# A change to a kernel

A Trainium2 kernel in Tile. Each change is traced through the code before it is run; then its result is given, and at the end why.

## The reference

~~~python
import math
import jax, jax.numpy as jnp
from jax import lax
import numpy as np
D_MODEL = 1024
BATCH = 1
SEQ = 512
DEPTH = 1
HEAD_DIM = 64
SWA_HEADS = 8
SWA_KV_HEADS = 2
SWA_GROUP = SWA_HEADS // SWA_KV_HEADS
WINDOW = 128
DIFF_HEADS = 4
DIFF_VDIM = 2 * HEAD_DIM
BLOCK = 128
D_FF = 2816
CONV_WIDTH = 3
RMS_EPS = 1e-6
NEG_INF = -1e30
SWA_Q = SWA_HEADS * HEAD_DIM
SWA_KV = SWA_KV_HEADS * HEAD_DIM
DIFF_QK = DIFF_HEADS * 2 * HEAD_DIM
DIFF_V = DIFF_HEADS * DIFF_VDIM
IN_COLS = SWA_Q + 2 * SWA_KV + 2 * DIFF_QK + DIFF_V + 2 * D_MODEL
kernel_name = "hybrid_swa_sink_diffattn_alibi_convffn_adaln"
def _rmsnorm(x, g):
    xf = x.astype(jnp.float32)
    y = xf * lax.rsqrt(jnp.mean(xf * xf, axis=-1, keepdims=True) + RMS_EPS)
    return (y * g.astype(jnp.float32)).astype(x.dtype)
def _alibi_slopes(n):
    return jnp.array([2.0 ** (-8.0 * (i + 1) / n) for i in range(n)], dtype=jnp.float32)
def _sliding_window_attention(q, k, v, sinks, slopes):
    b, s, _, d = q.shape
    nb = s // BLOCK
    qb = q.reshape(b, nb, BLOCK, SWA_KV_HEADS, SWA_GROUP, d)
    def with_prev(t):
        tb = t.reshape(b, nb, BLOCK, SWA_KV_HEADS, d)
        prev = jnp.concatenate([jnp.zeros_like(tb[:, :1]), tb[:, :-1]], axis=1)
        return jnp.concatenate([prev, tb], axis=2)
    kb, vb = with_prev(k), with_prev(v)
    scores = jnp.einsum('bnqkgd,bnskd->bnkgqs', qb, kb).astype(jnp.float32) * (d ** -0.5)
    qi = jnp.arange(BLOCK)[:, None]
    kj = jnp.arange(2 * BLOCK)[None, :]
    delta = qi + BLOCK - kj
    key_pos = jnp.arange(nb)[:, None, None] * BLOCK - BLOCK + kj[None]
    valid = (delta >= 0) & (delta < WINDOW) & (key_pos >= 0)
    bias = -slopes[:, :, None, None] * delta.astype(jnp.float32)
    scores = jnp.where(valid[None, :, None, None], scores + bias, NEG_INF)
    sink = jnp.broadcast_to(sinks.astype(jnp.float32).reshape(SWA_KV_HEADS, SWA_GROUP, 1, 1),
                            scores.shape[:-1] + (1,))
    probs = jax.nn.softmax(jnp.concatenate([scores, sink], axis=-1), axis=-1)[..., :-1]
    out = jnp.einsum('bnkgqs,bnskd->bnqkgd', probs.astype(v.dtype), vb)
    return out.reshape(b, s, SWA_HEADS * d)
def _diff_attention(q, k, v, lam, lam_init, subln_g, slopes):
    b, s = q.shape[:2]
    nb = s // BLOCK
    qb = jnp.moveaxis(q.reshape(b, nb, BLOCK, DIFF_HEADS, 2, HEAD_DIM), 1, 0)
    key_pos = jnp.arange(s)
    scale = HEAD_DIM ** -0.5
    def block_fn(args):
        qblk, n = args
        scores = jnp.einsum('bqhmd,bshmd->bhmqs', qblk, k).astype(jnp.float32) * scale
        q_pos = n * BLOCK + jnp.arange(BLOCK)
        delta = q_pos[:, None] - key_pos[None, :]
        scores = scores - slopes[:, None, None, None] * delta.astype(jnp.float32)
        scores = jnp.where(delta >= 0, scores, NEG_INF)
        p = jax.nn.softmax(scores, axis=-1)
        a = p[:, :, 0] - lam * p[:, :, 1]
        return jnp.einsum('bhqs,bshe->bqhe', a.astype(v.dtype), v)
    out = lax.map(block_fn, (qb, jnp.arange(nb)))
    out = jnp.moveaxis(out, 0, 1).reshape(b, s, DIFF_HEADS, DIFF_VDIM)
    out = _rmsnorm(out, subln_g) * (1.0 - lam_init)
    return out.reshape(b, s, DIFF_V)
def _conv_ffn(h, w_up, conv_w, conv_b, w_down):
    u = h @ w_up
    a, g = jnp.split(u, 2, axis=-1)
    s = a.shape[1]
    ap = jnp.pad(a, ((0, 0), (CONV_WIDTH - 1, 0), (0, 0)))
    a = ap[:, 0:s] * conv_w[0] + ap[:, 1:s + 1] * conv_w[1] + ap[:, 2:s + 2] * conv_w[2] + conv_b
    return (jax.nn.gelu(a, approximate=False) * g) @ w_down
def setup_inputs(seed: int = 0) -> dict:
    key = jax.random.key(seed)
    ks = jax.random.split(key, 20)
    nrm = lambda k, shape, s: jax.random.normal(k, shape, jnp.float32) * s
    D = D_MODEL
    return {
        "x": nrm(ks[0], (BATCH, SEQ, D), 1.0),
        "c": nrm(ks[1], (BATCH, D), 1.0),
        "w_ada": nrm(ks[2], (DEPTH, D, 6 * D), 0.5 * D ** -0.5),
        "b_ada": nrm(ks[3], (DEPTH, 6 * D), 0.02),
        "norm1_g": 1.0 + nrm(ks[4], (DEPTH, D), 0.02),
        "w_in": nrm(ks[5], (DEPTH, D, IN_COLS), D ** -0.5),
        "swa_sinks": nrm(ks[6], (DEPTH, SWA_HEADS), 1.0),
        "diff_lambda": nrm(ks[7], (DEPTH, 4, HEAD_DIM), 0.1),
        "diff_subln_g": 1.0 + nrm(ks[8], (DEPTH, DIFF_VDIM), 0.02),
        "w_branch_swa": nrm(ks[9], (DEPTH, SWA_Q, D), SWA_Q ** -0.5),
        "w_branch_diff": nrm(ks[10], (DEPTH, DIFF_V, D), DIFF_V ** -0.5),
        "w_out": nrm(ks[11], (DEPTH, D, D), D ** -0.5),
        "norm2_g": 1.0 + nrm(ks[12], (DEPTH, D), 0.02),
        "w_up": nrm(ks[13], (DEPTH, D, 2 * D_FF), D ** -0.5),
        "conv_w": nrm(ks[14], (DEPTH, CONV_WIDTH, D_FF), CONV_WIDTH ** -0.5),
        "conv_b": nrm(ks[15], (DEPTH, D_FF), 0.02),
        "w_down": nrm(ks[16], (DEPTH, D_FF, D), D_FF ** -0.5),
        "final_g": 1.0 + nrm(ks[17], (D,), 0.02),
    }
def reference(x, c, w_ada, b_ada, norm1_g, w_in, swa_sinks, diff_lambda, diff_subln_g,
              w_branch_swa, w_branch_diff, w_out, norm2_g, w_up, conv_w, conv_b, w_down, final_g):
    b, s, _ = x.shape
    sizes = [SWA_Q, SWA_KV, SWA_KV, DIFF_QK, DIFF_QK, DIFF_V, D_MODEL, D_MODEL]
    points = [int(p) for p in np.cumsum(sizes)[:-1]]
    slopes_swa = _alibi_slopes(SWA_HEADS).reshape(SWA_KV_HEADS, SWA_GROUP)
    slopes_diff = _alibi_slopes(DIFF_HEADS)
    cs = jax.nn.silu(c)
    for l in range(DEPTH):
        mod = cs @ w_ada[l] + b_ada[l]
        shift1, scale1, gate1, shift2, scale2, gate2 = [m[:, None, :] for m in jnp.split(mod, 6, axis=-1)]
        h = _rmsnorm(x, norm1_g[l]) * (1.0 + scale1) + shift1
        proj = h @ w_in[l]
        qa, ka, va, qd, kd, vd, ga, gd = jnp.split(proj, points, axis=-1)
        out_a = _sliding_window_attention(
            qa.reshape(b, s, SWA_HEADS, HEAD_DIM),
            ka.reshape(b, s, SWA_KV_HEADS, HEAD_DIM),
            va.reshape(b, s, SWA_KV_HEADS, HEAD_DIM),
            swa_sinks[l], slopes_swa)
        lam_init = 0.8 - 0.6 * math.exp(-0.3 * l)
        lp = diff_lambda[l].astype(jnp.float32)
        lam = jnp.exp(jnp.sum(lp[0] * lp[1])) - jnp.exp(jnp.sum(lp[2] * lp[3])) + lam_init
        out_d = _diff_attention(
            qd.reshape(b, s, DIFF_HEADS, 2, HEAD_DIM),
            kd.reshape(b, s, DIFF_HEADS, 2, HEAD_DIM),
            vd.reshape(b, s, DIFF_HEADS, DIFF_VDIM),
            lam, lam_init, diff_subln_g[l], slopes_diff)
        merged = (jax.nn.sigmoid(ga) * (out_a @ w_branch_swa[l])
                  + jax.nn.sigmoid(gd) * (out_d @ w_branch_diff[l]))
        x = x + gate1 * (merged @ w_out[l])
        h2 = _rmsnorm(x, norm2_g[l]) * (1.0 + scale2) + shift2
        x = x + gate2 * _conv_ffn(h2, w_up[l], conv_w[l], conv_b[l], w_down[l])
    return _rmsnorm(x, final_g)
_drawn_inputs = setup_inputs
def setup_inputs(seed=0):
    import zlib
    import numpy as np
    out = dict(_drawn_inputs(seed))
    spreads = {}
    factors = {'norm1_g': 8.0,
     'swa_sinks': 100.505,
     'diff_lambda': 3.973,
     'diff_subln_g': 27.309,
     'norm2_g': 8.0,
     'conv_b': 22.233,
     'final_g': 24.826}
    for name, (base, spread) in spreads.items():
        noise = np.random.default_rng([zlib.crc32(name.encode()), seed]).standard_normal(out[name].shape)
        drawn = base * np.exp(spread * noise) if base else spread * noise
        out[name] = __import__('jax').numpy.asarray(drawn.astype(out[name].dtype))
    for name, factor in factors.items():
        out[name] = (out[name] * factor).astype(out[name].dtype)
    return out
~~~

## The kernel

This version passes the check below. Parts that the changes do not touch are left out, as marked.

~~~python
from contextlib import ExitStack
import concourse.bass as bass
import concourse.tile as tile
from concourse import mybir
from concourse.masks import make_identity
from concourse._compat import with_exitstack
F32 = mybir.dt.float32
F32R = mybir.dt.float32r
AF = mybir.ActivationFunctionType
ALU = mybir.AluOpType
PSUM = bass.MemoryType.PSUM
P = 128
D = 1024
S = 512
KT = D // P
NT = S // P
DFF = 2816
FT = DFF // P
EPS = 1e-6
NEG = -1e30
LAM_INIT = 0.2
SWA_PAIRS = 4
DIFF_HEADS = 4
# ... lines 24 to 35 stand in the diff
@with_exitstack
def kernel_body(
    ctx: ExitStack,
    tc: tile.TileContext,
# ... lines 40 to 45 stand in the diff
    swa_sinks: bass.AP,
    diff_lambda: bass.AP,
    w_branch_swa: bass.AP,
    w_branch_diff: bass.AP,
    w_out: bass.AP,
    w_up: bass.AP,
    w_down: bass.AP,
    final_g: bass.AP,
    out: bass.AP,
):
# ... lines 56 to 58 left out
    def pool(name, bufs=1, space=None, stack=ctx):
        kw = {} if space is None else {"space": space}
        return stack.enter_context(tc.tile_pool(name=name, bufs=bufs, reuse_waits="tile", **kw))
    cpool = pool("const")
# ... lines 63 to 65 left out
    def bank(tag, bufs, shape, name, dt=F32):
# ... lines 67 to 71 left out
    def tbank(name, shape=(P, S)):
        return bank("t", 2, list(shape), name)
# ... lines 74 to 82 left out
    def split(hi, lo, src):
        nc.scalar.copy(hi, src)
        nc.vector.tensor_sub(lo, src, hi.bitcast(F32))
# ... lines 86 to 92 left out
                nc.tensor.matmul(o, lhs[a], rhs[b], start=start, stop=stop)
    ident = cpool.tile([P, P], F32, name="ident")
    make_identity(nc, ident)
    ones = cpool.tile([P, P], F32, name="ones")
    nc.gpsimd.memset(ones, 1.0)
    warm = cpool.tile([P, 1], F32, name="warm")
    nc.vector.memset(warm, 0.0)
# ... lines 100 to 107 stand in the diff
    blate, n1g, n2g = cols[:, 24:56], cols[:, 56:64], cols[:, 64:72]
    cv, sublnc = cols[:, 72:160], cols[:, 160:161]
    sink = cpool.tile([P, 8], F32, name="sink")
    lamv = cpool.tile([P, 4, 64], F32, name="lamv")
    def rstd_start(ssq, n, d, wpool, plus=None):
        ms = wpool.tile([P, n], F32, tag="rs_a", bufs=3, name="ms")
        if plus is None:
            nc.vector.tensor_scalar(ms, ssq, 1.0 / d, EPS, ALU.mult, ALU.add)
        else:
            nc.vector.scalar_tensor_tensor(ms, ssq, 1.0 / d, plus, ALU.mult, ALU.add)
        r0 = wpool.tile([P, n], F32, tag="rs_c", bufs=3, name="r0")
        nc.gpsimd.tensor_tensor(r0, ms, mhalf[:, :n], ALU.pow)
        return ms, r0
    def rstd_end(dst, ms, r0, n, wpool):
        t = wpool.tile([P, n], F32, tag="rs_b", bufs=3, name="rt")
        if n == 1:
            nc.vector.scalar_tensor_tensor(t, r0, r0, ms, ALU.mult, ALU.mult)
        else:
            nc.vector.tensor_mul(t, r0, r0)
            nc.vector.tensor_mul(t, t, ms)
        nc.vector.scalar_tensor_tensor(dst, t, -3.0, r0, ALU.add, ALU.mult)
    def rstd_m2(dst, ssq, n, d, wpool, plus=None):
        rstd_end(dst, *rstd_start(ssq, n, d, wpool, plus), n, wpool)
# ... lines 131 to 134 left out
    hTh, hTl = parts_of("h"), parts_of("l")
    p1 = ExitStack()
    pp = pool("p1", stack=p1)
    xT = big.tile([P, KT // 2, 2 * S], F32, tag="qa", name="xT")
    adaw, w0, wts = {}, {}, {}
    def load_ada(k):
        if k % 4 < 2:
            adaw[k] = big.tile([P, 2, D], F32, tag=("outh", "outl")[k % 4], name=f"adaw{k}")
# ... lines 143 to 149 stand in the diff
    def x_of(k):
# ... lines 151 to 158 stand in the diff
        load_w0(k)
    nc.sync.dma_start(sink, swa_sinks[0].partition_broadcast(P))
    nc.sync.dma_start(
        lamv.rearrange("p a b -> p (a b)"), diff_lambda[0].rearrange("a b -> (a b)").partition_broadcast(P)
    )
    acc = [sbank("aka"), sbank("aqa0"), sbank("aqa1"), fbank("av0"), fbank("av1"), vbank("ava"), tbank("av2"), tbank("av3")]
    FEATURES = {0: 0, 5: 1, 1: 2, 2: 3}
    TOKENS = {3: 0, 4: 1, 6: 2, 7: 3}
    man = ExitStack()
    man.enter_context(tc.manual_schedule(engines={nc.vector.engine, nc.scalar.engine, nc.tensor.engine, nc.gpsimd.engine}))
# ... lines 169 to 175 stand in the diff
    nc.vector.reciprocal(cs, cs)
    nc.vector.tensor_mul(cs, cs, ccol)
    csb = big.tile([P, D], F32, tag="row", name="csb")
    for hf in range(2):
        for k in range(4):
# ... lines 181 to 243 stand in the diff
        w, h = ((0, 0), (1, 0), (0, 1))[p]
        start, stop = k == 0 and p == 0, k == KT - 1 and p == 2
        ht = (hTh, hTl)[h][k]
        if i in FEATURES:
            c = FEATURES[i] * P
            nc.tensor.matmul(acc[i], wts[k][w][:, c : c + P], ht, start=start, stop=stop)
        else:
            t = TOKENS[i] * P
# ... lines 252 to 258 stand in the diff
                product(k, i, 0)
        elif part == 1:
# ... lines 261 to 268 stand in the diff
    for k in range(KT):
        n = k + 1
        mm_k(k, 0)
        if n < KT:
            split_hi(n)
# ... lines 274 to 281 stand in the diff
            h_low(n)
        mm_k(k, 2)
    qsc = cpool.tile([P, 4], F32, name="qsc")
    for i in range(4):
        nc.gpsimd.memset(qsc[0:64, i : i + 1], 2.0 ** (i - 2))
        nc.gpsimd.memset(qsc[64:128, i : i + 1], 2.0 ** (i + 2))
    dsw = cpool.tile([P, 256], F32, name="dsw")
# ... lines 289 to 291 left out
    ddf = cpool.tile([P, 512], F32, name="ddf")
# ... lines 293 to 298 left out
    at = ExitStack()
# ... lines 300 to 303 left out
    def evac(hi, lo, src, scale=None):
        if scale is None:
            nc.scalar.copy(hi, src)
            nc.vector.tensor_sub(lo, src, hi.bitcast(F32))
        else:
            nc.scalar.activation(hi, src, AF.Copy, scale=scale)
            nc.vector.scalar_tensor_tensor(lo, src, scale, hi.bitcast(F32), ALU.mult, ALU.subtract)
    def evac_q(i):
        evac(qa[:, i, 0], qa[:, i, 1], acc6[i], qsc[:, i : i + 1])
    evac(ka[:, 0], ka[:, 1], acc[0])
    evac(qa[:, 0, 0], qa[:, 0, 1], acc[1], qsc[:, 0:1])
    vv = [big.tile([P, DIFF_HEADS, S], F32R, tag=f"vv{g}", name=f"vv{g}") for g in "hl"]
    vaT = big.tile([P, S], F32, tag="sq2", name="vaT")
    def keep_v(i):
        t = TOKENS[i] * P
        evac(*(v[:, :, t : t + P] for v in vv), acc[i].rearrange("p (h d) -> p h d", d=P))
    keep_v(3)
    evac(qa[:, 1, 0], qa[:, 1, 1], acc[2], qsc[:, 1:2])
    keep_v(4)
    nc.scalar.copy(vaT, acc[5])
    keep_v(6)
    keep_v(7)
    def turn_va():
        pv = tbank("pva")
        for t in range(NT):
            nc.tensor.transpose(pv[:, t * P : (t + 1) * P], vaT[:, t * P : (t + 1) * P], ident)
        pv3 = pv.rearrange("p (t d) -> p t d", t=NT)
        for a, cc in ((0, 0), (64, 192)):
            evac(va[:, 0, :, cc : cc + 64], va[:, 1, :, cc : cc + 64], pv3[:, :, a : a + 64])
    with tc.issue_after(tiles[KT - 1, 0].ins):
        nsink = cpool.tile([P, 8], F32, name="nsink")
        nc.vector.tensor_scalar_mul(nsink, sink, -1.0)
    def load_tile(n, name):
        r = raw_tile([P, KT, P], name)
        nc.sync.dma_start(r, w_tiles[n])
        return split_pair(r, [P, KT, P], name)
    man = ExitStack()
    man.enter_context(tc.manual_schedule(engines={nc.tensor.engine}))
    units, loaded, later = [], [], []
    current, tick = [], [0]
    def prefetch(most=2):
        while units and len(loaded) < most:
            load, run = units.pop(0)
            loaded.append((load(), run))
    def fill(n):
        for _ in range(n):
            if not current:
                prefetch(2 if tick[0] else 1)
                if loaded:
                    wts, run = loaded.pop(0)
                    current.append(run(wts))
                    if tick[0]:
                        prefetch()
            if tick[0] in (2, 7):
                prefetch(1 if tick[0] == 2 else 2)
            if current:
                try:
                    next(current[0])
                except StopIteration:
                    current.clear()
# ... lines 364 to 369 left out
            if tick[0] >= ADA_START and tick[0] % ADA_EVERY == 0:
                next(ada, None)
    def after(n, fn):
        later.append([n, fn])
    def steps(o, wts, rhs, nk, k0=0, cl=slice(0, P)):
# ... lines 375 to 379 left out
    hT = (hTh, hTl)
    class Pair:
        pass
    def swa_scores(i, n0):
        if n0 == 0:
            c = pairs[i] = Pair()
            c.mx, c.nm, c.lsum, c.es = (
                ap.tile([P, 2, NT], F32, tag=t, bufs=2, name=f"{t}{i}") for t in ("mx", "nm", "lsum", "es")
            )
            c.sb = [ap.tile([P, 2, P], F32, tag="st0", bufs=2, name=f"st{i}_0")]
            c.sb += [ap.tile([P, 2, 256], F32, tag="st", bufs=ST, name=f"st{i}_{n}") for n in range(1, NT)]
# ... lines 391 to 393 left out
        for n in (n0, n0 + 1):
            w = P if n == 0 else 2 * P
            k0 = max(0, n - 1) * P
            qs, ks = slice(n * P, (n + 1) * P), slice(k0, k0 + w)
# ... lines 398 to 413 left out
    def swa_softmax(i):
        with tc.high_priority(offset=HP):
            c = pairs[i]
            for j in range(2):
# ... lines 418 to 420 left out
                nc.scalar.activation(c.es[:, j], c.nm[:, j], AF.Exp, bias=sink[:, h : h + 1])
                for n in range(NT):
                    w = P if n == 0 else 2 * P
                    nc.scalar.activation(
                        c.sb[n][:, j, :w], c.sb[n][:, j, :w], AF.Exp, bias=c.nm[:, j, n : n + 1], scale=slope,
# ... lines 426 to 429 left out
                for n in range(NT):
                    w = P if n == 0 else 2 * P
                    nc.vector.tensor_scalar_mul(c.sb[n][:, j, :w], c.sb[n][:, j, :w], c.lsum[:, j, n : n + 1])
    def swa_transpose(i, j):
# ... lines 434 to 436 left out
        for b in range(2):
            wb = 512 if b == 0 else 384
            tp = tbank(f"tp{i}_{j}_{b}")
            for m in range(wb // P):
                kb, n = 2 * b + m // 2, 2 * b + m // 2 + m % 2
                off = (kb - max(0, n - 1)) * P
                nc.tensor.transpose(tp[:, m * P : (m + 1) * P], c.sb[n][:, j, off : off + P], ident)
# ... lines 444 to 446 left out
    def swa_values(i):
        o = vbank(f"oa{i}")
        for j in range(2):
            ph, pl = pairs[i].pT[j]
            vs = slice(P * j, P * j + P)
# ... lines 452 to 461 left out
    def add_q(i):
        def q(wts):
            o = fbank(f"pqa{i}")
            yield from steps(o, wts, hT, KT)
            evac(qa[:, i, 0], qa[:, i, 1], o, qsc[:, i : i + 1])
        units.append((lambda: load_tile(TILE_QA + i, f"wqa{i}"), q))
    def add_head(h):
        def q(wts):
            t = heads[h] = ap.tile([P, 4, S], F32R, tag="qk", bufs=2, name=f"qk{h}")
            o = fbank(f"pq{h}")
            yield from steps(o, wts, hT, KT)
            evac(t[:, 0], t[:, 1], o, 2.0 ** (2 * h - 1))
        def k(wts):
            t = heads[h]
            o = fbank(f"pk{h}")
            yield from steps(o, wts, hT, KT)
            evac(t[:, 2], t[:, 3], o)
        for run, n in ((q, TILE_QD), (k, TILE_KD)):
            units.append((lambda n=n: load_tile(n + h, f"w{n}_{h}"), run))
    AW = 384
    def diff_scores(*ss):
        ops = []
        for s in ss:
            h, n = divmod(s, NT)
# ... lines 486 to 499 left out
        for s, sps, w in ops:
            h, n = divmod(s, NT)
# ... lines 502 to 511 left out
    def diff_softmax(s):
        with tc.high_priority(offset=HP):
            h, n = divmod(s, NT)
# ... lines 515 to 518 left out
            for m in range(2):
                nc.scalar.activation(
                    pm[m], pm[m], AF.Exp, bias=mx[:, m : m + 1], scale=slope, accum_out=lsum[:, m : m + 1]
# ... lines 522 to 527 left out
    def diff_transpose(s):
        h, n = divmod(s, NT)
        if n == 0:
            aTs[h] = [ap.tile([P, 1664], F32R, tag=g, bufs=2, name=f"{g}{h}") for g in ("aTh", "aTl")]
        tp = tbank(f"td{h}_{n}")
        for k in range(n + 1):
            nc.tensor.transpose(tp[:, k * P : (k + 1) * P], probs[s][:, k * P : (k + 1) * P], ident)
# ... lines 535 to 537 left out
    def diff_values(h):
        aTh, aTl = aTs[h]
        o = vbank(f"od{h}")
        for k in range(NT):
            q0 = k * P
            mm3(
                o[:, q0:], vv[0][:, h, k * P : (k + 1) * P], vv[1][:, h, k * P : (k + 1) * P],
                aTh[:, k * AW + q0 : k * AW + 512], aTl[:, k * AW + q0 : k * AW + 512],
                k == 0, k == NT - 1,
            )
        sq = big.tile([P, S], F32, tag="sq2", name=f"sq{h}")
        of = big.tile([P, S], F32, tag=("kvA", "kvB")[h % 2], name=f"of{h}")
        nc.scalar.activation(sq, o, AF.Square)
        nc.scalar.activation(of, o, AF.Copy, scale=sublnc)
        def stats():
            pss = tbank(f"pss{h}", (P, NT))
            for n in range(NT):
                nc.tensor.matmul(pss[:, n : n + 1], sq[:, n * P : (n + 1) * P], ones[:, 0:1], start=True, stop=True)
            rs = ap.tile([P, NT], F32, tag="drs", bufs=2, name=f"drs{h}")
            rstd_m2(rs, pss, NT, P, ap)
            def spread():
                rb = tbank(f"rb{h}")
                for n in range(NT):
                    nc.tensor.transpose(rb[:, n * P : (n + 1) * P], rs[:, n : n + 1].to_broadcast([P, P]), ident)
                nc.vector.tensor_mul(of, of, rb)
                split(vv[0][:, h], vv[1][:, h], of)
            after(NORM_LAG, spread)
        after(STAT_LAG, stats)
    late_mod = cpool.tile([P, 32], F32, name="late_mod")
    def ada_rows():
        for idx in range(32):
            r = raw_tile([P, D], f"ra{idx}")
            nc.sync.dma_start(r, w_ada_t[2 * D + idx * P : 2 * D + (idx + 1) * P, :])
            with tc.high_priority(offset=HP // 2) if tick[0] > ADA_EASY else ExitStack():
                nc.vector.tensor_tensor_reduce(r, r, csb, 1.0, 0.0, ALU.mult, ALU.add, late_mod[:, idx : idx + 1])
            yield
    pair_w = {}
    def add_gate_a(j):
        def gate(wts):
            o = fbank(f"pga{j}")
            yield from steps(o, wts, hT, KT)
            nc.scalar.activation(ta[:, j], o, AF.Tanh, scale=0.5)
        def load():
            if j % 2 == 0:
                r = raw_tile([P, 4, 2 * P], f"wba{j}")
                for a in range(2):
                    nc.sync.dma_start(
                        r[64 * a : 64 * a + 64],
                        wba[256 * a : 256 * a + 256, j * P : (j + 2) * P].rearrange("(i p) n -> p i n", p=64),
                    )
                pair_w["a"] = split_pair(r, [P, 4, 2 * P], f"wba{j}")
            return pair_w["a"]
        def branch(wts):
            o = fbank(f"pA{j}")
            rhs = [[outa[b][:, k] for k in range(4)] for b in range(2)]
            yield from steps(o, wts, rhs, 4, cl=slice(j % 2 * P, j % 2 * P + P))
            nc.vector.scalar_tensor_tensor(ta[:, j], ta[:, j], 1.0, o, ALU.add, ALU.mult)
        units.append((lambda: load_tile(TILE_GA + j, f"wga{j}"), gate))
        units.append((load, branch))
    pairs, firsts, scored, probs, aTs = {}, {}, {}, {}, {}
    ada = ada_rows()
    add_q(2)
    add_q(3)
# ... lines 601 to 606 stand in the diff
        fill(SWA_FILL[1])
        swa_scores(0, 2)
    with tc.issue_after(pairs[0].last.ins):
        swa_softmax(0)
        lp = cpool.tile([P, 2, 64], F32, name="lp")
        ls = cpool.tile([P, 2], F32, name="ls")
        nlam = cpool.tile([P, 1], F32, name="nlam")
# ... lines 614 to 620 left out
        fill(SWA_FILL[2] - 1)
    for i in range(SWA_PAIRS):
# ... lines 623 to 625 left out
        fill(SWA_FILL[3])
        swa_transpose(i, 0)
        fill(SWA_FILL[4])
# ... lines 629 to 631 left out
        fill(SWA_FILL[5])
        if more:
            swa_softmax(i + 1)
        fill(SWA_FILL[6])
        swa_values(i)
        fill(SWA_FILL[7])
    while units or loaded or current:
        fill(1)
    ta = big.tile([P, KT, S], F32, tag="qa", name="ta")
    for j in range(2):
        add_gate_a(j)
    diff_scores(0, 1)
    diff_softmax(0)
    diff_softmax(1)
# ... lines 646 to 656 stand in the diff
            diff_scores(*nxt)
        fill(DIFF_FILL[2])
        diff_transpose(s)
        for z in nxt:
            diff_softmax(z)
# ... lines 662 to 668 stand in the diff
    while units or loaded or current:
        fill(1)
    at.close()
    bp = pool("mlp")
    def gpart(i, shape, name, dt=F32):
        if i < 2:
            return big.tile(shape, dt, tag=("vvh", "vvl")[i], name=name)
        return bp.tile(shape, dt, tag=f"gT{i}", name=name)
    mg = [[bp.tile([P, 2, S], F32R, tag="gx", bufs=5, name=f"mg{i}{b}") for b in "hl"] for i in range(2)]
    mg += [[bp.tile([P, 2, S], F32R, tag="gx", bufs=5, name="mg2h"), bp.tile([P, 2, S], F32R, tag="y", name="mg2l")]]
    mg += [[bp.tile([P, 2, S], F32R, tag="fgb", name="mg3h"), gpart(5, [P, 2, S], "mg3l", F32R)]]
# ... lines 680 to 685 stand in the diff
            yield from steps(o, wts, hT, KT)
            tds[j] = tdall[:, j % 3]
            nc.scalar.activation(tds[j], o, AF.Tanh, scale=0.5)
        units.append((lambda: load_tile(TILE_GD + j, f"wgd{j}"), gate))
    def add_merge(j):
        def load():
            if j % 2 == 0:
                r = raw_tile([P, 4, 2 * P], f"wbd{j}")
                nc.sync.dma_start(r, wbd[:, j * P : (j + 2) * P].rearrange("(i p) n -> p i n", p=P))
                wb = gpart(3, [P, 2, 4, 2 * P], f"wbd{j}", F32R)
# ... lines 696 to 699 left out
        def branch(wts):
            o = sbank(f"pB{j}")
            rhs = [[vv[b][:, k] for k in range(4)] for b in range(2)]
            yield from steps(o, wts, rhs, 4, cl=slice(j % 2 * P, j % 2 * P + P))
# ... lines 704 to 707 left out
        units.append((load, branch))
    for j in range(KT):
# ... lines 710 to 712 left out
    add_merge(KT - 1)
    while units or loaded or current or later:
        fill(1)
    for _ in ada:
        fill(1)
    while later:
        fill(1)
    man.close()
    def brow(dst, src):
# ... lines 722 to 740 stand in the diff
    x1 = big.tile([P, NT, D], F32, tag="qa", name="x1")
    for t in range(NT):
        nc.sync.dma_start(x1[:, t], xd[t * P : (t + 1) * P, :])
    def eight(name):
        return [
            [tbank(name + "0"), tbank(name + "1")],
            [fbank(name + "2"), fbank(name + "3")],
# ... lines 748 to 750 left out
    def load_rows(src, k, name, gate):
        r = raw_tile([P, D], name)
        nc.sync.dma_start(r, src[k * P : (k + 1) * P, :])
        nc.vector.tensor_mul(r, r, gate)
        return split_pair(r, [P, D], name)
    def tok_proj(acc, lh, ll, wts, nk, done, half_done=None):
        def step(k, t, hfs=(0, 1)):
# ... lines 758 to 760 left out
            for hf in hfs:
                sl = slice(hf * S, (hf + 1) * S)
                nc.tensor.matmul(acc[t][hf], a, wh[:, sl], start=k == 0, stop=False)
                nc.tensor.matmul(acc[t][hf], a, wl[:, sl], start=False, stop=False)
            for hf in hfs:
                sl = slice(hf * S, (hf + 1) * S)
                nc.tensor.matmul(acc[t][hf], b, wh[:, sl], start=False, stop=k == nk - 1)
        for k in range(nk - TAIL):
            for t in range(NT):
                step(k, t)
        for t in range(NT):
            for hfs in ((0,), (1,)) if t == NT - 1 else ((0, 1),):
                for k in range(nk - TAIL, nk):
                    step(k, t, hfs)
                if half_done is not None:
                    half_done(t, hfs)
# ... lines 777 to 781 left out
    wo = [load_rows(wout, k, f"wo{k}", g1b) for k in range(KT)]
    def add_and_stat(acc, dst, x, wpool, name):
        ss = []
        for hf in range(2):
            sl = slice(hf * S, (hf + 1) * S)
            nc.vector.tensor_add(dst[:, sl], x[:, sl], acc[hf])
            sq = wpool.tile([P, S], F32, tag="sq2", bufs=1, name=f"sq{name}{hf}")
            s1 = wpool.tile([P, 1], F32, tag="ss2", bufs=8, name=f"ss{name}{hf}")
            nc.scalar.activation(sq, dst[:, sl], AF.Square, accum_out=s1)
            if hf == 0:
                nc.vector.tensor_scalar(s1, s1, 1.0 / D, EPS, ALU.mult, ALU.add)
            ss.append(s1)
        rs = wpool.tile([P, 1], F32, tag="rs2", bufs=4, name=f"rs{name}")
        rstd_m2(rs, ss[1], 1, D, wpool, plus=ss[0])
# ... lines 796 to 804 left out
    W, R = {}, {}
    def load_raw(dst, blocks):
        nc.sync.dma_start(dst, upblock(*blocks[0]))
        for blk in blocks[1:]:
            nc.gpsimd.dma_start(dst, upblock(*blk), accum_op=ALU.add)
        return dst
# ... lines 811 to 820 left out
    SRC = dict(p1="a11", m5="s1", m6="s1", p2="a12", m7="s3", p3="s1", p4="a22")
    def sum_w(J, name):
        src = R[J, SRC[name]]
        nc.vector.tensor_add(src, src, R[J, "a11" if name == "m6" else "a12"])
    def cast_w(J, name):
# ... lines 826 to 828 left out
        nc.scalar.copy(W[J, name][0], R[J, SRC[name]])
# ... lines 830 to 832 left out
    def prep(J, name, dst=None):
        if dst is not None:
            split(dst[0], dst[1], R[J, SRC[name]])
            W[J, name] = dst
# ... lines 837 to 845 left out
    st = gpart(3, [P, 2, 4, 256], "s1_t1")
# ... lines 847 to 864 left out
    def psum(J, name):
        if name in ("m5", "p3"):
            b, h = bV, J % 2
        elif name == "p2":
# ... lines 869 to 873 left out
    def mul_slot(J, name, us=(0, 1)):
# ... lines 875 to 877 left out
        for u in us:
            cu = slice(u * P, (u + 1) * P)
            for k in range(4):
                for x, (w, b) in enumerate(((wh, bh_), (wh, bl_), (wl, bh_))):
                    nc.tensor.matmul(
                        o[u], w[:, k, cu], b[:, k], start=name in ("p1", "m5", "p2") and k == 0 and x == 0,
                        stop=k == 3 and x == 2, skip_group_check=True,
                    )
    def conv_bias(J, u):
        j = 2 * J + u
        nc.scalar.activation(grow(j), av[J][:, u], AF.Identity, bias=cv[:, 66 + j : 67 + j], scale=cv[:, 44 + j : 45 + j])
# ... lines 889 to 898 left out
    def behind(J, name):
# ... lines 900 to 904 left out
        lo, hi = slice(0, H), slice(H, S)
        for u in range(2):
            cc = grow(2 * J + u)
            if name == "p1":
                nc.scalar.copy(a[:, u, lo], o[u])
            elif name == "m5":
                nc.scalar.copy(g2[:, u], o[u])
            elif name == "m6":
                nc.scalar.copy(a[:, u, hi], o[u])
            elif name == "p2":
                nc.vector.tensor_add(a[:, u, lo], a[:, u, lo], o[u])
            elif name == "m7":
                nc.vector.scalar_tensor_tensor(g2[:, u], g2[:, u], -1.0, o[u], ALU.mult, ALU.subtract)
            elif name == "p3":
                nc.vector.tensor_add(a[:, u, hi], a[:, u, hi], o[u])
            elif name == "p4":
                nc.vector.scalar_tensor_tensor(cc[:, lo], o[u], -1.0, cc[:, lo], ALU.mult, ALU.mult)
            elif name == "c22":
# ... lines 923 to 925 left out
    def out_step(t, k, hfs=(0, 1)):
        wh, wl = wo[k]
        a, b = (m[k][:, t * P : (t + 1) * P] for m in (mgh, mgl))
        for hf in hfs:
            sl = slice(hf * S, (hf + 1) * S)
            nc.tensor.matmul(oacc[t][hf], a, wh[:, sl], start=k == 0, stop=False)
            nc.tensor.matmul(oacc[t][hf], a, wl[:, sl], start=False, stop=False)
        for hf in hfs:
            sl = slice(hf * S, (hf + 1) * S)
            nc.tensor.matmul(oacc[t][hf], b, wh[:, sl], start=False, stop=k == KT - 1)
    ssq, r2, xns = {}, {}, {}
    def add_x(t, hf):
        sl = slice(hf * S, (hf + 1) * S)
        nc.vector.tensor_add(x1[:, t, sl], x1[:, t, sl], oacc[t][hf])
    def square2(t, hfs=(0, 1)):
        for hf in hfs:
            sq = big.tile([P, S], F32, tag="sq2", name=f"sqo{t}{hf}")
            ssq[t, hf] = bp.tile([P, 1], F32, tag="ss2", bufs=8, name=f"sso{t}{hf}")
            nc.scalar.activation(sq, x1[:, t, hf * S : (hf + 1) * S], AF.Square, accum_out=ssq[t, hf])
    def norm_a(t):
        nc.vector.tensor_scalar(ssq[t, 0], ssq[t, 0], 1.0 / D, EPS, ALU.mult, ALU.add)
        r2[t] = rstd_start(ssq[t, 1], 1, D, bp, plus=ssq[t, 0])
# ... lines 948 to 954 left out
    def norm_halves(t, rs):
        nc.vector.tensor_scalar_mul(xns[t][:, :S], x1[:, t, :S], rs)
        nc.scalar.activation(xns[t][:, S:], x1[:, t, S:], AF.Copy, scale=rs)
    def turn2(t, g):
        tp = tbank(f"th{t}_{g}", (P, 2, 256))
        for kk in range(2):
            for u in range(2):
                nc.tensor.transpose(
                    tp[:, kk, u * P : (u + 1) * P], xns[t + u][:, (2 * g + kk) * P : (2 * g + kk + 1) * P], ident
                )
        return tp
    def mod_one(dst, tp, g, kk, on_vector=False):
        k = 2 * g + kk
        if on_vector:
            nc.vector.tensor_scalar(dst[:, kk], tp[:, kk], a2c[:, k : k + 1], s2c[:, k : k + 1], ALU.mult, ALU.add)
        else:
            nc.scalar.activation(dst[:, kk], tp[:, kk], AF.Identity, bias=s2c[:, k : k + 1], scale=a2c[:, k : k + 1])
    def ks(g):
        return slice(2 * (g % 2), 2 * (g % 2) + 2)
    def early(g, part):
        src = (b11, b21)[g // 2][:, ks(g)]
        hi, lo = bh[:, g // 2, ks(g)], bl[:, g // 2, ks(g)]
        if part == "act":
            mod_one(src, tps[g], g, 0)
        elif part == "vec":
            mod_one(src, tps[g], g, 1, True)
        elif part == "hi":
            nc.scalar.copy(hi, src)
        else:
            nc.vector.tensor_sub(lo, src, hi.bitcast(F32))
    def hi_t(i, src, q=slice(0, 4)):
        nc.scalar.copy(tt[i][:, 0, q], src[:, q])
    def lo_t(i, src, q=slice(0, 4)):
        nc.vector.tensor_sub(tt[i][:, 1, q], src[:, q], tt[i][:, 0, q].bitcast(F32))
    for k in range(KT - TAIL):
        for t in range(NT):
            out_step(t, k)
    last = range(KT - TAIL, KT)
# ... lines 993 to 995 left out
    def hi_early(i):
        nc.scalar.copy(W[1, f"p{i}"][0], R[1, f"a1{i}"])
# ... lines 998 to 1001 left out
    lo_early(1, slice(0, 4))
# ... lines 1003 to 1058 left out
    bt = gpart(4, [P, 2, 4, 256], "braw2")
# ... lines 1060 to 1251 left out
    def add_s4(g):
        sl = slice(*grp[g])
        nc.vector.tensor_sub(s4[:, sl], s2[:, sl], ablock(g, 1, 0))
    def add_s3(g):
        nc.vector.tensor_sub(ablock(g, 0, 1), s2[:, slice(*grp[g])], ablock(g, 1, 1))
    passes = [
        ("m1", dX, chained, lambda g: ablock(g, 0, 0), (0, 1), add_s2),
        ("m5", dZ, chained, lambda g: ablock(g, 0, 1), (1, 1), add_s4),
        ("m6", dY, chained, lambda g: s2[:, slice(*grp[g])], (1, 0), add_s3),
        ("p2", dX, streamed, lambda g: ablock(g, 1, 0), None, None),
        ("p3", dZ, seconds, lambda g: s4[:, slice(*grp[g])], (0, 1), None),
# ... lines 1263 to 1267 left out
    def square(t, hf):
        sq = big.tile([P, S], F32, tag="sq2", name=f"sqd{t}{hf}")
        s1 = bp.tile([P, 1], F32, tag="ss2", bufs=8, name=f"ssd{t}{hf}")
        nc.scalar.activation(sq, x1[:, t, hf * S : (hf + 1) * S], AF.Square, accum_out=s1)
        parts[t, hf] = s1
    def stat_start(t):
        a, b = parts[t, 0], parts[t, 1]
        nc.vector.tensor_scalar(a, a, 1.0 / D, EPS, ALU.mult, ALU.add)
        parts[t] = rstd_start(b, 1, D, bp, plus=a)
# ... lines 1277 to 1284 left out
    def after_pass(name):
        V = nc.vector
        two = range(2)
        if name == "m1":
            for u in two:
                nc.scalar.copy(m1[:, u], dX[u])
        elif name == "m6":
# ... lines 1292 to 1299 left out
        elif name == "m7":
# ... lines 1301 to 1314 left out
        elif name == "p3":
# ... lines 1316 to 1326 left out
        elif name == "p2":
# ... lines 1328 to 1336 left out
    def last_mul(u, sl=slice(0, S)):
        nc.vector.tensor_mul(m1[:, u, sl], dW[u][:, sl], gate(0)[:, sl])
    def last_add(u, sl=slice(0, S)):
        nc.vector.tensor_add(res(2 + u, 0)[:, sl], res(2 + u, 0)[:, sl], m1[:, u, sl])
        sq = big.tile([P, S], F32, tag="sq2", name=f"sqe{u}_{sl.start}")
        s1 = bp.tile([P, 1], F32, tag="ss2", bufs=8, name=f"sse{u}_{sl.start}")
        nc.scalar.activation(sq[:, sl], res(2 + u, 0)[:, sl], AF.Square, accum_out=s1)
        return s1
    def last_gain(u, sl=slice(0, S)):
        nc.vector.tensor_mul(m1[:, u, sl], res(2 + u, 0)[:, sl], fgb[:, sl])
    def partial(s1, plus=EPS):
        nc.vector.tensor_scalar(s1, s1, 1.0 / D, plus, ALU.mult, ALU.add)
# ... lines 1349 to 1352 left out
    def last_scale2(u, rs, q):
        nc.scalar.activation(res(2 + u, 1), e2[:, u], AF.Copy, scale=rs)
        q.dma_start(od[(2 + u) * P : (3 + u) * P, S:], res(2 + u, 1))
    def last_rows(todo):
# ... lines 1357 to 1360 left out
        c0, c1 = slice(0, H), slice(H, S)
# ... lines 1362 to 1364 left out
        for sl in (c0, c1):
            for g in todo:
                multiply(len(passes) - 1, g, 1, sl)
        for u in range(2):
            nc.scalar.activation(x1[:, u], x1[:, u], AF.Copy, scale=stat_end(u))
# ... lines 1370 to 1374 left out
        r0 = rstd_start(s0, 1, D, bp, plus=part[0])
# ... lines 1376 to 1378 left out
        rstd_end(rs0, *r0, 1, bp)
# ... lines 1380 to 1382 left out
        r1 = rstd_start(s2, 1, D, bp, plus=s1)
# ... lines 1384 to 1407 left out
    def multiply(i, g, u, sl=slice(0, S)):
# ... lines 1409 to 1411 left out
        cu = slice(u * P, (u + 1) * P)
        for q in range(n):
            first_mm = name in first and g == 0 and q == 0
            last_mm = g == len(grp) - 1 and q == n - 1
            for x, (a, b) in enumerate(((ah, wh), (ah, wl), (al, wh))):
                nc.tensor.matmul(
                    bank2[u][:, sl], a[:, q, cu], b[:, q, sl], start=first_mm and x == 0, stop=last_mm and x == 2,
                    skip_group_check=name not in first,
# ... lines 1420 to 1424 left out
    for i in range(len(passes)):
# ... lines 1426 to 1431 left out
            for u in range(2):
                multiply(i, g, u)
        if tail:
            last_rows(range(NG - tail, NG))
        else:
            tasks = after_pass(passes[i][0])
            if i < 2:
# ... lines 1439 to 1445 stand in the diff
def kernel(**inputs):
    import numpy as _np
    import concourse.bacc as _bacc
    from concourse.bass_utils import run_bass_kernel_spmd as _run
    nc = _bacc.Bacc("TRN2", target_bir_lowering=False, num_devices=1)
    arrays, args = {}, []
    by_column = [
        _np.asarray(inputs[name]).reshape(-1, P).T
        for name in ("c", "b_ada", "norm1_g", "norm2_g", "conv_w", "conv_b", "diff_subln_g")
    ]
    laid = dict(inputs)
# ... lines 1457 to 1462 stand in the diff
        [w[:, 512:768], qa[:, 0], qa[:, 1], w[:, 1792:2304]], axis=1
    ).reshape(KT, P, D)
    rest = _np.concatenate([qa[:, 2], qa[:, 3], w[:, 768:1792], w[:, 2304:]], axis=1)
    laid["w_tiles"] = rest.reshape(KT, P, -1, P).transpose(2, 1, 0, 3)
    for name in _INS:
        a = _np.ascontiguousarray(laid[name])
        arrays[f"in_{name}_dram"] = a
        args.append(nc.dram_tensor(f"in_{name}_dram", a.shape, mybir.dt.from_np(a.dtype), kind="ExternalInput").ap())
    for i, (shape, dtype) in enumerate(_OUTS):
        dt = mybir.dt.from_np(_np.dtype(dtype))
# ... lines 1473 to 1477 left out
~~~

## The check

Each version is built for the chip and then run in the instruction-level simulator with its race detector on. The run must end, and the outputs must be finite and agree with the reference within bounds. A version can fail by a data race, a semaphore race, a deadlock, NaN or inf, wrong values, a read of memory that it has not written, or a refusal by the build. The simulator fills memory that was never written with NaN and refuses most reads of bytes that still belong to an earlier tile. Tile gives a tile its slot at its first write; tiles of one tag take their slots in the order in which the code first writes them, while other ready work may be reordered; a deadlock over slots is found when the kernel is built.

## Change 1, to the kernel above

~~~diff
--- before.py
+++ after.py
@@ -24,12 +24,13 @@
 WB = 3
 HP = 100000
 ST = 6
-ADA_EVERY = 8
+ADA_EVERY = 7
 ADA_EASY = 20
-ADA_START = 4
+ADA_START = 16
+G1_AT = 12
 STAT_LAG = 10
 NORM_LAG = 16
-SWA_FILL = (2, 2, 5, 2, 2, 2, 2, 3)
+SWA_FILL = (0, 3, 6, 2, 2, 2, 2, 3)
 DIFF_FILL = (3, 2, 4, 2)
 NCOL = 161
 TILE_QA, TILE_QD, TILE_KD, TILE_GA, TILE_GD = -2, 2, 6, 10, 18
@@ -40,6 +41,7 @@
     x: bass.AP,
     x_t: bass.AP,
     columns: bass.AP,
+    w_ada_0: bass.AP,
     w_ada_t: bass.AP,
     w_first: bass.AP,
     w_tiles: bass.AP,
@@ -100,8 +102,6 @@
     nc.scalar.activation(warm, warm, AF.Exp)
     mhalf = cpool.tile([P, 4], F32, name="mhalf")
     nc.gpsimd.memset(mhalf, -0.5)
-    zeros = cpool.tile([P, NT], F32, name="zeros")
-    nc.gpsimd.memset(zeros, 0.0)
     cols = cpool.tile([P, NCOL], F32, name="cols")
     nc.scalar.dma_start(cols, columns)
     ccol, bsh, bsc1 = cols[:, 0:8], cols[:, 8:16], cols[:, 16:24]
@@ -143,7 +143,8 @@
         else:
             adaw[k] = pp.tile([P, 2, D], F32, tag="adaw", bufs=2, name=f"adaw{k}")
         for j in range(2):
-            nc.sync.dma_start(adaw[k][:, j], w_ada_t[(1 - j) * D + k * P : (1 - j) * D + (k + 1) * P, :])
+            src = w_ada_t[(1 - j) * D + k * P : (1 - j) * D + (k + 1) * P, :] if k or j else w_ada_0
+            nc.sync.dma_start(adaw[k][:, j], src)
     def load_w0(k):
         w0[k] = raw_tile([P, D], f"w0_{k}")
         nc.sync.dma_start(w0[k], w_first[k])
@@ -151,8 +152,7 @@
         return xT[:, k // 2, k % 2 * S : k % 2 * S + S]
     for p in range(KT // 2):
         nc.sync.dma_start(xT[:, p], x_t[p])
-        if p == 2:
-            load_ada(0)
+    load_ada(0)
     load_w0(0)
     for k in range(1, KT):
         load_ada(k)
@@ -169,7 +169,7 @@
     def keep_warm(n):
         for i in range(n):
             nc.tensor.matmul(acc[5][:, :P], ones, ones, start=True, stop=True)
-    keep_warm(4)
+    keep_warm(10)
     cs = cpool.tile([P, 8], F32, name="cs")
     nc.scalar.activation(cs, ccol, AF.Exp, scale=-1.0)
     nc.vector.tensor_scalar_add(cs, cs, 1.0)
@@ -181,63 +181,68 @@
             nc.tensor.transpose(
                 acc[hf][:, k * P : (k + 1) * P], cs[:, 4 * hf + k : 4 * hf + k + 1].to_broadcast([P, P]), ident
             )
-        nc.scalar.copy(csb[:, hf * S : (hf + 1) * S], acc[hf])
     nc.vector.tensor_scalar_add(bsc1, bsc1, 1.0)
     nc.vector.tensor_scalar_mul(n1g, n1g, -0.5)
     nc.vector.tensor_scalar_mul(sublnc, sublnc, -0.5 * (1.0 - LAM_INIT))
     cb = cpool.tile([P, 8], F32, name="cb")
     nc.vector.tensor_mul(cb, bsc1, n1g)
-    mods = {}
+    nc.vector.tensor_copy(csb[:, :S], acc[0])
+    mods = {k: pp.tile([P, 16], F32, tag="mod", bufs=3, name=f"mod{k}") for k in range(KT)}
     def mod_rows(k, j):
-        if k not in mods:
-            mods[k] = pp.tile([P, 16], F32, tag="mod", bufs=3, name=f"mod{k}")
         a = adaw[k][:, j]
         nc.vector.tensor_tensor_reduce(a, a, csb, 1.0, 0.0, ALU.mult, ALU.add, mods[k][:, 2 + j : 3 + j])
-    def mod_end(k):
+    def mod_end(k, sums):
         m = mods[k]
-        nc.scalar.activation(m[:, 0:1], m[:, 2:3], AF.Identity, bias=cb[:, k : k + 1], scale=n1g[:, k : k + 1])
-        nc.scalar.activation(m[:, 1:2], m[:, 3:4], AF.Identity, bias=bsh[:, k : k + 1])
+        nc.scalar.activation(m[:, 0:1], sums[0], AF.Identity, bias=cb[:, k : k + 1], scale=n1g[:, k : k + 1])
+        nc.scalar.activation(m[:, 1:2], sums[1], AF.Identity, bias=bsh[:, k : k + 1])
     def split_hi(k):
         pl, nb = (wp, WB) if k % 2 == 0 else (pp, 2)
         wts[k] = [pl.tile([P, D], F32R, tag=g, bufs=nb, name=f"{g}0{k}") for g in ("whi", "wlo")]
         nc.scalar.copy(wts[k][0], w0[k])
     def split_lo(k):
         nc.vector.tensor_sub(wts[k][1], w0[k], wts[k][0].bitcast(F32))
-    stat = acc[6][:, 0:NT]
-    nc.tensor.matmul(stat, ones, zeros, start=True, stop=True)
-    def sums(sq):
-        for c in range(2):
-            for t in range(NT):
-                nc.tensor.matmul(
-                    stat[:, t : t + 1], sq[:, c, t * P : (t + 1) * P], ones[:, 0:1], start=False, stop=True,
-                    skip_group_check=True,
-                )
+    NB = 48
+    def head_mod():
+        for a in range(KT):
+            nc.tensor.matmul(
+                acc[3][:, :NB], adaw[0][:, 0, a * P : (a + 1) * P], cs[:, a : a + 1].to_broadcast([P, NB]),
+                start=a == 0, stop=a == KT - 1,
+            )
+    stat = acc[6][:, : NT * NB].rearrange("p (t n) -> p t n", n=NB)
+    keep_warm(3)
+    def sums(p):
+        for t in range(NT):
+            nc.tensor.matmul(
+                stat[:, t], sqs[p][:, t * P : (t + 1) * P], ones[:, :NB], start=p == 0, stop=p == KT // 2 - 1,
+                skip_group_check=True,
+            )
+    sqs = [pp.tile([P, 2 * S], F32, tag="sq", bufs=4, name=f"sq{p}") for p in range(KT // 2)]
     for p in range(KT // 2):
-        sq = pp.tile([P, 2, S], F32, tag="sq", bufs=2, name=f"sq{p}")
-        if p < 3:
-            nc.scalar.activation(sq.rearrange("p c s -> p (c s)"), xT[:, p], AF.Square)
-        else:
-            mod_rows(0, 0)
-            nc.scalar.activation(sq[:, 0], xT[:, p, :S], AF.Square)
-            nc.vector.tensor_mul(sq[:, 1], xT[:, p, S:], xT[:, p, S:])
-        sums(sq)
-        keep_warm(4)
-    ms, r0 = rstd_start(stat, NT, D, pp)
+        nc.scalar.activation(sqs[p], xT[:, p], AF.Square)
+        if p == 1:
+            nc.scalar.copy(csb[:, S:], acc[1])
+        nc.vector.tensor_add(sqs[p][:, :S], sqs[p][:, :S], sqs[p][:, S:])
+        sums(p)
+    ms, r0 = rstd_start(stat[:, :, 0], NT, D, pp)
+    head_mod()
     mod_rows(0, 1)
     rst = pp.tile([P, NT], F32, name="rst")
     rstd_end(rst, ms, r0, NT, pp)
-    mod_end(0)
+    keep_warm(2)
     split_hi(0)
+    mod_end(0, [acc[3][:, 0:1], mods[0][:, 3:4]])
     for t in range(NT):
         nc.tensor.transpose(acc[7][:, t * P : (t + 1) * P], rst[:, t : t + 1].to_broadcast([P, P]), ident)
     rstb = pp.tile([P, S], F32, name="rstb")
     hfs, tiles = {}, {}
-    def scale_x(k):
-        nc.vector.tensor_mul(x_of(k), x_of(k), acc[7] if k == 0 else rstb)
-    def h_tile(k):
-        hfs[k] = pp.tile([P, S], F32, tag="hf", bufs=2, name=f"hf{k}")
-        for dst in (hTh[k], hfs[k]):
-            tiles[k] = nc.scalar.activation(dst, x_of(k), AF.Identity, bias=mods[k][:, 1:2], scale=mods[k][:, 0:1])
+    ALL = slice(0, S)
+    def scale_x(k, sl=ALL):
+        nc.vector.tensor_mul(x_of(k)[:, sl], x_of(k)[:, sl], (rstb if k else acc[7])[:, sl])
+    def h_tile(k, which, sl=ALL):
+        if k not in hfs:
+            hfs[k] = pp.tile([P, S], F32, tag="hf", bufs=2, name=f"hf{k}")
+        dst = (hTh[k], hfs[k])[which]
+        tiles[k] = nc.scalar.activation(dst[:, sl], x_of(k)[:, sl], AF.Identity, bias=mods[k][:, 1:2], scale=mods[k][:, 0:1])
     def h_low(k):
         tiles[k, 0] = nc.vector.tensor_sub(hTl[k], hfs[k], hTh[k].bitcast(F32))
     def product(k, i, p):
@@ -252,7 +257,7 @@
             nc.tensor.matmul(acc[i], ht[:, t : t + P], wts[k][w][:, S:], start=start, stop=stop)
     def mm_k(k, part):
         if k < KT - 1:
-            for i in range(8):
+            for i in (3, 4, 6, 0, 1, 2, 5, 7) if k == 0 else range(8):
                 product(k, i, part)
         elif part == 0:
             for i in range(8):
@@ -261,8 +266,11 @@
             for i in range(8):
                 product(k, i, 1)
                 product(k, i, 2)
-    scale_x(0)
-    h_tile(0)
+    keep_warm(4)
+    for sl in (slice(0, S // 2), slice(S // 2, S)):
+        scale_x(0, sl)
+        h_tile(0, 0, sl)
+    h_tile(0, 1)
     nc.scalar.copy(rstb, acc[7])
     split_lo(0)
     h_low(0)
@@ -274,8 +282,9 @@
             scale_x(n)
             mod_rows(n, 0)
             mod_rows(n, 1)
-            mod_end(n)
-            h_tile(n)
+            mod_end(n, [mods[n][:, 2 + j : 3 + j] for j in range(2)])
+            for x in range(2):
+                h_tile(n, x)
         mm_k(k, 1)
         if n < KT:
             split_lo(n)
@@ -601,6 +610,7 @@
     add_head(0)
     add_head(1)
     with tc.issue_after(tiles[KT - 1].ins):
+        prefetch(1)
         fill(SWA_FILL[0])
     swa_scores(0, 0)
     with tc.issue_after(pairs[0].last.ins):
@@ -646,11 +656,14 @@
     fill(DIFF_FILL[0])
     for s in range(4 * DIFF_HEADS):
         h, n = divmod(s, NT)
-        if n == 0 and 0 < h < 3:
-            add_head(h + 1)
-        elif s == 12:
-            add_gate_a(2)
-            add_gate_a(3)
+        if n == 3 and h < 2:
+            waiting = units[:]
+            units.clear()
+            add_head(h + 2)
+            units.extend(waiting)
+        if n == 0 and h:
+            for j in ((2,), (3,), (4, 5))[h - 1]:
+                add_gate_a(j)
         fill(DIFF_FILL[1])
         nxt = {0: (), 1: (s + 1,), 2: (s + 1,), 3: (s + 1, s + 2)}[n] if s < 15 else ()
         if nxt:
@@ -662,7 +675,7 @@
         if n == 0 and h:
             diff_values(h - 1)
             fill(DIFF_FILL[3])
-    for j in range(4, KT):
+    for j in range(6, KT):
         add_gate_a(j)
     fill(1)
     diff_values(DIFF_HEADS - 1)
@@ -680,6 +693,19 @@
     mgh, mgl = ([mg[k // 2][b][:, k % 2] for k in range(KT)] for b in range(2))
     tdall = gpart(2, [P, 3, S], "tdall")
     tds = {}
+    g1b = gpart(4, [P, D], "g1b")
+    g1c, s2c, a2c, g2c = (late_mod[:, 8 * i : 8 * i + 8] for i in range(4))
+    nc.vector.tensor_add(g1c, g1c, blate[:, 0:8])
+    nc.vector.tensor_scalar_mul(g1c, g1c, 0.5)
+    def spread_half(dst, src, name, hf):
+        pr = tbank(f"{name}{hf}")
+        for k in range(4):
+            nc.tensor.transpose(pr[:, k * P : (k + 1) * P], src[:, 4 * hf + k : 4 * hf + k + 1].to_broadcast([P, P]), ident)
+        nc.scalar.copy(dst[:, hf * S : (hf + 1) * S], pr)
+    def spread_rows(dst, src, name):
+        for hf in range(2):
+            spread_half(dst, src, name, hf)
+    after(G1_AT, lambda: spread_rows(g1b, g1c, "pg1"))
     def add_gate_d(j):
         def gate(wts):
             o = fbank(f"pgd{j}")
@@ -722,19 +748,9 @@
         nc.gpsimd.dma_start(dst, src.partition_broadcast(P))
     TAIL = 3
     xnp = [gpart(i, [P, 2, D], f"xn{i}") for i in range(2)]
-    g1b = gpart(4, [P, D], "g1b")
-    nc.vector.tensor_add(late_mod, late_mod, blate)
-    g1c, s2c, a2c, g2c = (late_mod[:, 8 * i : 8 * i + 8] for i in range(4))
-    nc.vector.tensor_scalar_mul(g1c, g1c, 0.5)
+    nc.vector.tensor_add(late_mod[:, 8:], late_mod[:, 8:], blate[:, 8:])
     nc.vector.scalar_tensor_tensor(a2c, a2c, 1.0, n2g, ALU.add, ALU.mult)
     nc.vector.tensor_scalar_mul(a2c, a2c, -0.5)
-    def spread_rows(dst, src, name):
-        for hf in range(2):
-            pr = tbank(f"{name}{hf}")
-            for k in range(4):
-                nc.tensor.transpose(pr[:, k * P : (k + 1) * P], src[:, 4 * hf + k : 4 * hf + k + 1].to_broadcast([P, P]), ident)
-            nc.scalar.copy(dst[:, hf * S : (hf + 1) * S], pr)
-    spread_rows(g1b, g1c, "pg1")
     g2row = big.tile([P, D], F32, tag="row", name="g2row")
     spread_rows(g2row, g2c, "pg2")
     g2b = [g2row[:, hf * S : (hf + 1) * S] for hf in range(2)]
@@ -1439,7 +1455,7 @@
                 for _ in tasks:
                     pass
 _INS = [
-    "x", "x_t", "columns", "w_ada_t", "w_first", "w_tiles", "swa_sinks", "diff_lambda",
+    "x", "x_t", "columns", "w_ada_0", "w_ada_t", "w_first", "w_tiles", "swa_sinks", "diff_lambda",
     "w_branch_swa", "w_branch_diff", "w_out", "w_up", "w_down", "final_g",
 ]
 _OUTS = [((1, 512, 1024), "float32")]
@@ -1457,6 +1473,8 @@
     laid["columns"] = _np.concatenate(by_column, axis=1)
     laid["w_ada_t"] = _np.asarray(inputs["w_ada"])[0].T
     laid["x_t"] = _np.asarray(inputs["x"])[0].T.reshape(KT // 2, 2, P, S).transpose(0, 2, 1, 3)
+    ada = _np.asarray(inputs["w_ada"])[0].reshape(KT, P, -1, P)
+    laid["w_ada_0"] = ada[:, :, KT].transpose(1, 0, 2).reshape(P, D)
     w = _np.asarray(inputs["w_in"])[0]
     qa = w[:, :512].reshape(D, 2, 4, 64).transpose(0, 2, 1, 3).reshape(D, 4, P)
     laid["w_first"] = _np.concatenate(
~~~

### Trace

1. Hunks in order.
   - Constants: `ADA_EVERY` 7, `ADA_START` 16, new `G1_AT`, `SWA_FILL` (0, 3, 6, ...).
   - New input `w_ada_0`, in the signature, `_INS` and `laid`.
   - `zeros` removed.
   - `load_ada(0)` reads `w_ada_0` for j = 0 and moves after the four `xT` loads.
   - `keep_warm` counts change (bank `acc[5]`).
   - `csb` halves are copied by Vector and later Scalar. `mods` is made up front (tag "mod", bufs 3). `mod_end` takes `sums`. `head_mod` goes into `acc[3]`.
   - `stat` becomes [P, 4, 48] in `acc[6]`, with a new `sums`. `sqs` has 4 buffers.
   - `scale_x` and `h_tile` take slices. `mm_k(0, .)` has a new product order.
   - `prefetch(1)` is added before `fill(0)`.
   - Diff phase: `add_head(h + 2)` at n == 3, and gates spread over the heads.
   - `g1b`, `g1c` and `spread_rows` move before the d gates, run through `after(G1_AT, ...)`.

2. `w_ada_0`: the array [1024, 6144] is reshaped to (8, 128, 48, 128). Index 8 on axis 2 is columns 1024..1151, the first 128 of scale1. After the transpose, element [p, a*128+c] is W[a*128+p, 1024+c], shape [128, 1024]. `if k or j else w_ada_0` picks it only at k = 0, j = 0, and `adaw[0][:, 0]` is [128, 1024]. The layout is right.

3. `head_mod`: for a = 0..7, lhsT is `adaw[0][:, 0, a*P:(a+1)*P]` and rhs is `cs[:, a:a+1]` broadcast to 48 columns. The output at partition c is the sum over p and a of W[a*128+p, 1024+c]·c_silu, which is what `mods[0][:, 2:3]` held. There is one open group in bank `acc[3]`, start at a = 0 and stop at a = 7. `mod_end(0, [acc[3][:, 0:1], mods[0][:, 3:4]])` reads it on Scalar, and `mod_rows(0, 1)` writes column 3 first. The later `product(0, 3, 0)` starts its own group after that read, by the tracked dependency. `head_mod` is sound.

4. `csb`: `nc.vector.tensor_copy(csb[:, :S], acc[0])` and `nc.scalar.copy(csb[:, S:], acc[1])` at p = 1 both come before `mod_rows(0, 1)`, the first reader. Both banks were filled by the transposes. Nothing is missing.

5. `sums`, first trip. Can four column groups in one bank each carry start? `stat[:, t]` covers fp32 columns 48t..48t+47 of `acc[6]`, so all four lie in one 2 KiB bank and on the same 128 partitions. The call is `start=p == 0`, with p outer and t inner. At p = 0:
   - t = 0: start clears the bank's bits, writes columns 0..47, sets their bits.
   - t = 1: start clears the whole bank again, columns 0..47 included (their data stays); writes 48..95.
   - t = 2: the same, and only 96..143 stay set.
   - t = 3: the same, and only 144..191 stay set.

   The Trainium skill's PSUM page states that a first matmul's clear covers the whole 2 KiB bank over the written quadrants, and that a matmul without it overwrites where the bit is clear.

6. `sums`, second trip. At p = 1 start is False. For t = 0, 1, 2 the bits are clear, so the p = 1 product overwrites the p = 0 partial sum and sets the bits. For t = 3 the bits are set, so it adds. p = 2 and p = 3 then add everywhere. Result: `stat[:, 3]` holds all four pairs; `stat[:, 0..2]` hold pairs 1..3 only, 768 of 1024 features.

7. Does any line close this? The old code opened with `nc.tensor.matmul(stat, ones, zeros, start=True, stop=True)` and used `start=False` throughout, so every bit was set over zeros. The diff removes that matmul along with `zeros`. `keep_warm(3)` writes `acc[5]`, another bank. `skip_group_check=True` silences the group check. TensorE matmuls complete in program order, so the loss is the same on every schedule.

8. Size of the effect. `rstd_start(stat[:, :, 0], NT, D, pp)` divides by 1024. For tokens 0..383 the mean square comes out near 0.75 of the true one, so the reciprocal root is near 1.155 of the right value. `rst` feeds `rstb` and `acc[7]`, and through them every h tile. The normalised part of h is about 15 percent too large on three quarters of the tokens, which changes attention scores, values and gates. With norm1_g scaled by 8 the scores are sharp, so the change is not slight. Everything stays finite, since the sum is still positive.

9. `sqs`: Scalar squares 1024 columns, then Vector adds the halves into `[:, :S]`; `sums` reads t*128 slices of that half. Every element is written. Two more 4 KiB buffers go into `pp`; the other tiles' sizes are partly left out, so that total cannot be formed.

10. `mods`: eight tiles share three slots. First writes come in k order and each is read by `h_tile(k)` before slot k+3 is needed. The sliced `scale_x(0, sl)` and `h_tile(0, 0, sl)` cover 0..255 and 256..511, then `h_tile(0, 1)` reads all 512. No gap.

11. Diff phase: `add_head(2)` enters at s = 3, after the scores of s = 3 were issued at s = 2, so the "qk" slot of head 0 can be freed. Is head 3 complete before `diff_scores(12, 13)` at s = 11? From `fill(3)` to that call there are 75 ticks. G0, B0, G1, B1, Q2, K2, G2, B2, Q3, K3 come before it. At 8 ticks per full unit and 4 per branch this is 68; at 9 and 5 it is 78. The body of `steps` is left out, so the count stays undecided.

12. Weight pair of gate 2: it stays held across the Q3, K3 and G3 loads. With slots drawn from a free pool, G3 takes the slot Q3 releases. The body of `split_pair` is left out; no cycle is shown.

13. `g1c`: it needs `late_mod[:, 0:8]`, rows 0..7. Multiples of 7 from 21 put the eighth row at tick 70, while the swa and diff fills alone exceed 150. `late_mod[:, 8:]` gets its bias later, so no column gets it twice. `g1b` keeps tag gT4 ahead of "braw2".

14. Weighing: the fault of steps 5 to 7 is certain on every schedule and raises no build or run error. Step 11 is only possible, on an unseen line. The forecast is a run that ends with finite but wrong outputs.

Verdict before the run: it gives wrong values (chance of passing: 4 in 100).

### Result

The version gave wrong values.

~~~text
output 0 (1, 512, 1024): relative error 4.769e-01 (under 2e-2 is asked for); farthest at (0, 303, 326): 94.09748840332031 for -104.02577209472656
~~~

## Trying a fix

Steps 5 to 7 found it: relative error 4.769e-01 against 2e-2, farthest at token 303, below 384, where `stat[:, 2]` lost pair 0. The repair must clear the bank of `acc[6]` once, before the first column group only, so the other groups overwrite and then add.

~~~diff
--- before.py
+++ after.py
@@ -214,5 +214,5 @@
         for t in range(NT):
             nc.tensor.matmul(
-                stat[:, t], sqs[p][:, t * P : (t + 1) * P], ones[:, :NB], start=p == 0, stop=p == KT // 2 - 1,
+                stat[:, t], sqs[p][:, t * P : (t + 1) * P], ones[:, :NB], start=p == 0 and t == 0, stop=p == KT // 2 - 1,
                 skip_group_check=True,
             )
~~~

At p = 0 only t = 0 clears the bank; the groups at t = 1, 2, 3 find clear bits and overwrite disjoint columns, so nothing unwritten is added. From p = 1 every group adds. No tile, space or instruction count changes. The finished, finite run already speaks against a deadlock or an unwritten read of head 3 in step 11. A second wrong value hidden under the first error remains possible, though no printed line shows one. Chance of passing: 92 in 100.

The patched version passed the check.

The run confirms the cause on the simulator; the patched version was not run on a chip. The patch cures the fault: one start clears the bits, and TensorE order puts it first. It gives up nothing of the change, and no other printed place shows the slip. The "must" of the try, with its "so the other groups overwrite and then add", is too strict: with one covering start over zeros, as before the change, every group would only add, and that would also serve.

## Why change 1 failed

The skill's PSUM page states the deciding rule: a start clears the written-bits, not the data, of the whole 2 KiB bank over the written quadrants, and a matmul without start overwrites where the bit is clear. By the same page, measured on trn2, a chip would give the same wrong sums with no error. Before the change, one covering matmul over the four `stat` columns, with `start=False` in `sums`, protected these lines.

The trace in hindsight. The forecast before the first run was right, and steps 5 to 7 decided it. Step 10 has a loose end: "before slot k+3 is needed" should name tile k+3, since there are three slots. Step 11 rested on the left-out body of `steps`, step 12 on that of `split_pair`, and step 9 left the space total open; those lines are untouched by the repair, and the patched version, which passed, settles all three for this check.

To carry over. When several accumulation groups share one PSUM bank and quadrant and their matmuls interleave, check that no start falls between the first and the last matmul of another group. Either only the first matmul there carries start, over every quadrant used, and the groups write disjoint columns, or the region is zeroed first, by one covering start over zeros or by a Vector memset, and no later matmul of the groups carries start.
